# A change to a kernel

A Trainium2 kernel in raw Bass. Each change is traced through the code before it is run; then its result is given, and at the end why.

## The inputs

From the reference program:

~~~python
D_MODEL = 1024
BATCH = 1
SEQ = 512
DEPTH = 2
HEAD_DIM = 64
N_HEADS = D_MODEL // HEAD_DIM
MOBA_HEADS = N_HEADS // 4
DIL_HEADS = N_HEADS - MOBA_HEADS
SB_HEAD_DIM = 128
SB_HEADS = D_MODEL // SB_HEAD_DIM
MOBA_BLOCK = 256
MOBA_TOPK = 3
DILATED_PAIRS = ((128, 1), (512, 4), (2048, 16))
Q_BLOCK = 128
SB_GROUP_BLOCKS = 8
SB_CUM = 64
FFN_DIM = ((8 * D_MODEL // 3 + 127) // 128) * 128
CONV_WIDTH = 3
ROPE_THETA = 10000.0
LN_EPS = 1e-5
N_EVEN = (DEPTH + 1) // 2
N_ODD = DEPTH // 2
DEEPNORM_ALPHA = (2 * DEPTH) ** 0.25
DEEPNORM_BETA = (8 * DEPTH) ** -0.25
kernel_name = "hybrid_moba_dilated_stickbreak_convffn"
_drawn_inputs = setup_inputs
def setup_inputs(seed: int = 0) -> dict:
    key = jax.random.key(seed)
    ks = jax.random.split(key, 20)
    D, F = D_MODEL, FFN_DIM
    sd = D ** -0.5
    def qkv_weight(k0, n):
        a, b, c = jax.random.split(k0, 3)
        wq = jax.random.normal(a, (n, D, D), jnp.float32) * sd
        wk = jax.random.normal(b, (n, D, D), jnp.float32) * sd
        wv = jax.random.normal(c, (n, D, D), jnp.float32) * sd * DEEPNORM_BETA
        return jnp.concatenate([wq, wk, wv], axis=-1)
    return {
        "x": jax.random.normal(ks[0], (BATCH, SEQ, D), jnp.float32),
        "w_qkv_ab": qkv_weight(ks[1], N_EVEN),
        "w_o_ab": jax.random.normal(ks[2], (N_EVEN, D, D), jnp.float32) * sd * DEEPNORM_BETA,
        "w_qkv_c": qkv_weight(ks[3], N_ODD),
        "w_o_c": jax.random.normal(ks[4], (N_ODD, D, D), jnp.float32) * sd * DEEPNORM_BETA,
        "ln_mix_g": 1.0 + 0.02 * jax.random.normal(ks[5], (DEPTH, D), jnp.float32),
        "ln_mix_b": 0.02 * jax.random.normal(ks[6], (DEPTH, D), jnp.float32),
        "w_up": jax.random.normal(ks[7], (DEPTH, D, 2 * F), jnp.float32) * sd * DEEPNORM_BETA,
        "conv_w": jax.random.normal(ks[8], (DEPTH, CONV_WIDTH, 2 * F), jnp.float32) * CONV_WIDTH ** -0.5,
        "conv_b": 0.01 * jax.random.normal(ks[9], (DEPTH, 2 * F), jnp.float32),
        "w_down": jax.random.normal(ks[10], (DEPTH, F, D), jnp.float32) * F ** -0.5 * DEEPNORM_BETA,
        "ln_ffn_g": 1.0 + 0.02 * jax.random.normal(ks[11], (DEPTH, D), jnp.float32),
        "ln_ffn_b": 0.02 * jax.random.normal(ks[12], (DEPTH, D), jnp.float32),
    }
def setup_inputs(seed=0):
    import zlib
    import numpy as np
    out = dict(_drawn_inputs(seed))
    spreads = {}
    factors = {'conv_b': 29.443}
    for name, (base, spread) in spreads.items():
        noise = np.random.default_rng([zlib.crc32(name.encode()), seed]).standard_normal(out[name].shape)
        drawn = base * np.exp(spread * noise) if base else spread * noise
        out[name] = __import__('jax').numpy.asarray(drawn.astype(out[name].dtype))
    for name, factor in factors.items():
        out[name] = (out[name] * factor).astype(out[name].dtype)
    return out
~~~

## The kernel

This version passes the check below. Parts that the changes do not touch are left out, as marked.

~~~python
from contextlib import ExitStack
from itertools import chain
import concourse.bass as bass
from concourse import mybir
F32 = mybir.dt.float32
F32R = mybir.dt.float32r
ACT = mybir.ActivationFunctionType
ALU = mybir.AluOpType
P = 128
S, D, DEPTH = 512, 1024, 2
F = ((8 * D // 3 + 127) // 128) * 128
KD = D // P
KF = F // P
NT = S // P
# ... lines 15 to 45 left out
def build(nc, x_in, xt_in, w_stream, ident_in, rope_in, mask_in, tri_in, conv_in, ln_in, out):
    ctx = ExitStack()
    with ctx:
        def sb(name, shape, dt=F32, stack=ctx):
            return stack.enter_context(nc.sbuf_tensor(name, shape, dt))
        def sem(name):
            return ctx.enter_context(nc.semaphore(name))
        bank = [ctx.enter_context(nc.psum_tensor(f"bank{b}", [P, 512], F32)) for b in range(8)]
# ... lines 54 to 58 left out
        xt_hi = sb("xt_hi", [P, KD, S], F32R)
        xt_lo = sb("xt_lo", [P, KD, S], F32R)
# ... lines 61 to 67 left out
        x = sb("x", [P, NT, D])
# ... lines 69 to 81 left out
        stat = sb("stat", [P, NT, 10])
        with ExitStack() as st:
            v_all = sb("v_all", [P, NT, D], stack=st)
            v_pos = [sb(f"v_pos{s}", [P, NT, P], stack=st) for s in range(2)]
            probs_t = [sb(f"probs_t{h}", [P, NT, S], stack=st) for h in range(2)]
# ... lines 87 to 111 left out
        with ExitStack() as st:
            sb("below_x_raw", [P, KF - 4, S], stack=st)
            x_raw = sb("x_raw", [P, 2, KD, P], stack=st)
# ... lines 115 to 130 left out
        xt_full = [sem(f"xt_full{p}") for p in range(NT)]
# ... lines 132 to 153 left out
        both = "q_mm q_ok k_ok s_mm p_ok t_mm tev_a tev_v v_pos pv ot_hi ot_lo "
        A = [Phase("a0", both + "q_cp k_cp q_sw k_sw q_m k_m s_rd ex rc p_ok1"),
             Phase("a1", both + "zm ab e1 ln sp sc rr")]
        N = [Phase(f"n{i}", "rows sum mean sq lv y0 va nt mulg xn") for i in range(2 * DEPTH)]
        T = [Phase(f"t{i}", "mm hi lo" if i else "hi hi_v lo") for i in range(2 * DEPTH)]
# ... lines 159 to 164 left out
            def at(self, n, count):
                return self.by[n], self.l * self.each[n] + count
        both_halves = {n: sem(f"w_{n}") for n in Half.each}
        U = W = [Half(both_halves, l) for l in range(DEPTH)]
# ... lines 169 to 183 left out
        def _(sp):
            sp.dma_start(w_raw[0][:, 0:UNIT], w_stream[0, :, 0:UNIT]).then_inc(first_full, 16)
            for p in range(1, NT):
# ... lines 187 to 196 left out
            def load_after(c):
                l, m = (c - 2) // PER_LAYER, (c - 2) % PER_LAYER - AT_UP - FIRST
                if 0 <= m < NW:
                    sp.wait_ge(*W[l].at("lo_p", 5 * m + 5))
# ... lines 201 to 212 left out
            for c in range(2, ahead):
                load(c)
                if c == 2:
                    swaps(0)
                    sp.wait_ge(T[0]["lo"], NT)
                    for t in range(NT):
# ... lines 219 to 227 left out
            for t in range(NT - 1):
                if t < 2:
                    sp.wait_ge(N_LAST["shifted"], t + 1)
                else:
                    sp.wait_ge(N[-1]["xn"], 1)
                sp.dma_start(out[t * P:(t + 1) * P, :], x[:, t, :]).then_inc(out_done, 16)
            for g in range(2):
                part = slice(g * HALF, (g + 1) * HALF)
                sp.wait_ge(N[-1]["xn"], 2 + g)
                sp.dma_start(out[(NT - 1) * P:NT * P, part], x[:, NT - 1, part]).then_inc(out_done, 16)
            sp.wait_ge(out_done, 16 * (NT + 1))
        @block.gpsimd
        def _(pool):
# ... lines 241 to 251 left out
            def q_sum(slot, i):
# ... lines 253 to 255 left out
                pool.tensor_tensor(qa_raw[slot][:, :], qc[:, :], qs[:, :], ALU.add).then_inc(a["q_m"], 1)
# ... lines 257 to 261 left out
            for l in range(DEPTH):
# ... lines 263 to 273 left out
                        pool.wait_ge(even_full, 32)
                        q_cos(0)
                        q_sum(0, 0)
                    if (l, c) == (0, 2):
                        q_rest(0, 0)
                for sname in ("act", "dve"):
                    pool.wait_ge(V[l][sname], NT)
                def take_values(j, it=0):
                    pool.tensor_copy(v_pos[j % 2][:, :, :], v_all[:, :, bass.ds((2 * it + j) * P, P)])\
                        .then_inc(A[l]["v_pos"], 1)
                def even_position(j, it=0, last=False):
                    a, i = A[0], 2 * it + j
                    n, after = (j + 1) % 2, i + 1
                    pool.wait_ge(a["p_ok"], 4 * i + 2)
                    rest(b + AT_QK + 2 + j, it, (1,))
                    q_cos(after)
                    pool.wait_ge(a["p_ok"], 4 * i + 3)
                    q_sum(n, after)
                    take_values(j + 1, it)
                    q_rest(n, after)
                    if not last:
                        pool.wait_ge(a["k_ok"], after + 1)
                        rest(b + AT_QK + 3 + j, it, (0,))
                def odd_position(j, it=0):
                    pool.wait_ge(w_used, b + AT_QK + 2 * it + j + 1)
                    take_values(j, it)
                    if j < NPOS - 1:
                        rest(b + AT_QK + 2 + j, it)
                if l == 0:
                    take_values(0)
                    rest(b + AT_QK + 2, 0, (0,))
                    even_position(0)
                    with pool.Fori(0, 2) as it:
                        even_position(1, it)
                        even_position(2, it)
                    even_position(1, 2)
                    even_position(2, 2, True)
                else:
                    with pool.Fori(0, 3) as it:
                        odd_position(0, it)
                        odd_position(1, it)
                    odd_position(6)
                    odd_position(7)
                pool.wait_ge(lo_ready, 2 * whole(b + AT_O + 1) + 1)
                rest(b + AT_O + 1, 0, (1,))
                if l:
                    rest(b + AT_O + 2)
                else:
                    pool.wait_ge(lo_ready, 2 * whole(b + AT_O + 3))
                rest(b + AT_O + 3)
# ... lines 324 to 333 stand in the diff
                    pool.tensor_tensor(t_lo[:, row, :, part], t_raw[:, row, :, part],
                                       t_hi[:, row, :, part].bitcast(F32), ALU.subtract).then_inc(w["tl_p"], 1)
                def w_rest(m, e, src):
                    s, part = operand(l, e)
                    pool.wait_ge(*w.at("hi", 7 * m + HEADS.index(e) + 1))
                    pool.tensor_tensor(w_lo[s][:, part], src, w_hi[s][:, part].bitcast(F32),
                                       ALU.subtract).then_inc(w["lo_p"], 1)
                def gate(f):
                    pool.wait_ge(*u.at("sg", f + 1))
# ... lines 343 to 351 stand in the diff
                    t_rest(T4, j, 4 * j + 4)
                for m in range(NW):
                    raw = w_raw[(b + AT_UP + FIRST + m) % 2]
                    if m:
                        w_rest(m, W11, raw[:, 0:Q])
                    w_rest(m, SUM_Q, qs_raw[m % 2][:, 0, :])
                    if m:
                        gate(m)
                    w_rest(m, W22, raw[:, 2 * Q:3 * Q])
                    w_rest(m, SUM_1, qs_raw[m % 2][:, 1, :])
                    if not m:
                        gate(m)
                    w_rest(m, W12, raw[:, Q:2 * Q])
                gate(KF - 2)
                rest(b + AT_DN)
                gate(KF - 1)
                for c in range(b + AT_DN + 1, b + PER_LAYER):
                    rest(c)
            for t in range(2):
                pool.wait_ge(N_LAST["scaled"], t + 1)
                pool.tensor_tensor(x[:, t, :], x[:, t, :], shift[:, :], ALU.add).then_inc(N_LAST["shifted"], 1)
        @block.scalar
        def _(act):
            def heads(c, it=0, used=True):
                act.wait_ge(raw_full[c % 2], filled(c, it))
                if used:
                    act.wait_ge(w_used, c + 2 * it - 1)
                act.activation(w_hi[slot(c)][:, :], w_raw[c % 2][:, :], ACT.Copy).then_inc(hi_ready, 2)
            def unit_heads(c, used):
                act.wait_ge(raw_full[c % 2], filled(c, 0))
                if used:
                    act.wait_ge(w_used, c - 1)
                for u in range(2):
                    part = slice(u * UNIT, (u + 1) * UNIT)
                    act.activation(w_hi[slot(c)][:, part], w_raw[c % 2][:, part], ACT.Copy).then_inc(hi_ready, 1)
            def load_gain(i):
                for row, dst in ((0, gain), (1, shift)):
                    act.dma_start(dst[:, :], ln_in[i, row:row + 1, :].broadcast_to([P, D])).then_inc(gb_full, 16)
            def xt_heads(i, t):
                act.wait_ge(T[i]["mm"], t + 1)
                for g in range(2):
# ... lines 393 to 398 stand in the diff
                act.activation(ln_junk[:, :], x[:, t, :], ACT.Square, bias=stat[:, t, 2:3],
                               accum_out=stat[:, t, 3:4]).then_inc(n["sq"], 1)
                act.wait_ge(n["sq"], t + 1)
                act.activation(stat[:, t, 4:5], stat[:, t, 3:4], ACT.Ln, bias=eps[:, 0:1],
                               scale=4.0 / D).then_inc(n["lv"], 1)
                act.wait_ge(n["lv"], t + 1)
                act.activation(stat[:, t, 5:6], stat[:, t, 4:5], ACT.Exp, scale=-0.5).then_inc(n["y0"], 1)
            def values(l):
                for t in range(NT):
                    if t < NT - 1:
                        act.wait_ge(V[l]["rows"], t + 1)
                    else:
                        act.wait_ge(w_used, l * PER_LAYER + AT_QK + 1)
                    act.activation(v_all[:, t, 0:HALF], bank[2 * t][:, :], ACT.Copy).then_inc(V[l]["act"], 1)
            def turn_out(a, j, g, dense):
                act.wait_ge(a["t_mm"], g + 1)
                act.activation(probs_t[0][:, 0:j + 1, j * P:(j + 1) * P],
                               bank[turn_bank(j, dense)][:, 0:(j + 1) * P].rearrange("p (k q) -> p k q", q=P),
                               ACT.Copy).then_inc(a["tev_a"], 1)
            def out_heads(a, i, slot, dense=True):
                act.wait_ge(a["pv"], i + 1)
                act.activation(a_hi[:, bass.ds(i, 1), :],
                               out_bank(slot, dense)[:, :].rearrange("p (a q) -> p a q", a=1),
                               ACT.Copy).then_inc(a["ot_hi"], 1)
            def query_copied(i):
                a = A[0]
                act.wait_ge(a["q_mm"], i + 1)
                act.activation(qc[:, :], bank[0][:, :], ACT.Copy, scale=-MOBA_SCALE).then_inc(a["q_cp"], 1)
            def q_heads(s, i):
                a = A[0]
                act.wait_ge(a["q_m"], 4 * i + 3)
                act.activation(qa_hi[s][:, :], qa_raw[s][:, :], ACT.Copy).then_inc(a["q_m"], 1)
            def k_heads(s, i):
                a = A[0]
                act.wait_ge(a["k_m"], 4 * i + 3)
                act.activation(ka_hi[s][:, :], ka_raw[s][:, :], ACT.Copy).then_inc(a["k_m"], 1)
            def even_body(b, c, it, dense, before, early):
                a = A[0]
                i = c + 2 * it
                def exps(qi):
                    L = (qi + 1) * P
                    for h in range(2):
                        act.wait_ge(a["s_rd"], 8 * i + 2 * qi + h + 1)
                        e, m = probs[h][qi % 2][:, 0:L], sm[:, h, qi % 2, :]
                        act.activation(e, e, ACT.Exp, bias=m[:, 0:1], scale=-1.0,
                                       accum_out=m[:, 1:2]).then_inc(a["ex"], 1)
                def divide(qi):
                    e = probs[1][qi % 2][:, 0:(qi + 1) * P]
                    act.wait_ge(a["rc"], 8 * i + 2 * qi + 2)
                    act.activation(e, e, ACT.Copy, scale=sm[:, 1, qi % 2, 2:3]).then_inc(a["p_ok1"], 1)
                def turned(n):
                    act.wait_ge(a["t_mm"], 3 * i + n + 1)
                    if n == 0:
                        act.activation(probs_t[1][:, 0, 0:2 * P], bank[5][:, 0:2 * P], ACT.Copy)
                        act.activation(probs_t[1][:, 1, P:2 * P], bank[5][:, 2 * P:3 * P],
                                       ACT.Copy).then_inc(a["tev_a"], 1)
                    else:
                        act.activation(probs_t[1][:, 0:n + 2, (n + 1) * P:(n + 2) * P],
                                       bank[5][:, 0:(n + 2) * P].rearrange("p (k q) -> p k q", q=P),
                                       ACT.Copy).then_inc(a["tev_a"], 1)
# ... lines 459 to 467 left out
                if dense:
                    act.wait_ge(w_used, b + AT_QK + i + 2)
                    act.activation(kc[:, :], bank[1][:, :], ACT.Copy).then_inc(a["k_cp"], 1)
# ... lines 471 to 481 left out
            def odd_body(b, c, it, dense, before, early):
# ... lines 483 to 509 left out
                if dense:
                    act.wait_ge(a["q_mm"], i + 2)
                    act.activation(qa[(c + 1) % 2][:, :], bank[0][:, :], ACT.Copy,
# ... lines 513 to 515 left out
                if dense:
                    act.wait_ge(w_used, b + AT_QK + i + 2)
                    act.activation(ka[(c + 1) % 2][:, :], bank[1][:, :], ACT.Copy).then_inc(a["k_ok"], 1)
# ... lines 519 to 523 left out
            def piece_heads(p):
                act.wait_ge(xt_full[p], 16)
                act.activation(xt_piece(xt_hi, p), turned_x(p), ACT.Copy).then_inc(T[0]["hi"], 1)
            act.wait_ge(first_full, 16)
            act.activation(w_hi[0][:, 0:HALF], w_raw[0][:, 0:HALF], ACT.Copy).then_inc(first_head, 1)
            piece_heads(0)
            act.activation(w_hi[0][:, HALF:UNIT], w_raw[0][:, HALF:UNIT], ACT.Copy).then_inc(hi_ready, 1)
            act.wait_ge(raw_full[0], 16)
            act.activation(w_hi[0][:, UNIT:2 * UNIT], w_raw[0][:, UNIT:2 * UNIT], ACT.Copy).then_inc(hi_ready, 1)
# ... lines 533 to 537 left out
            for l in range(DEPTH):
                b = l * PER_LAYER
                if l == 0:
# ... lines 541 to 543 left out
                    act.activation(kc[:, :], bank[1][:, :], ACT.Copy).then_inc(a["k_cp"], 1)
                    body = even_body
                else:
                    a = A[1]
                    act.wait_ge(a["q_mm"], 1)
                    act.activation(qa[0][:, :], bank[0][:, :], ACT.Copy, scale=SB_SCALE).then_inc(a["q_ok"], 1)
                    act.wait_ge(w_used, b + 1)
                    act.activation(ka[0][:, :], bank[1][:, :], ACT.Copy).then_inc(a["k_ok"], 1)
# ... lines 552 to 586 left out
                w, u = W[l], U[l]
                for i, after in ((2 * l, b + AT_O + 4), (2 * l + 1, b + PER_LAYER)):
                    if i % 2:
                        def chunk_heads(c, it=0, used=True):
# ... lines 591 to 594 left out
                            act.activation(a_hi[:, 2 * (c % 2):2 * (c % 2) + 2, :],
                                           h_all[:, bass.ds(2 * j, 2), :], ACT.Copy).then_inc(DN[l]["a_hi"], 1)
# ... lines 597 to 606 left out
                        def t_head(row, j, src, seen):
                            act.wait_ge(*w.at("ts", seen))
                            act.activation(t_hi[:, row, :, j * P:(j + 1) * P], src, ACT.Copy).then_inc(w["th"], 1)
                        def w_head(e, src):
                            s, part = operand(l, e)
                            act.activation(w_hi[s][:, part], src, ACT.Copy).then_inc(w["hi"], 1)
# ... lines 613 to 617 left out
                        def keep_first(n, again=True):
# ... lines 619 to 621 left out
                            act.activation(for_gates[:, 0, :], bank[4][:, 0:TOK], ACT.Copy).then_inc(w["cp"], 1)
# ... lines 623 to 629 left out
                        def up_body(c, it, first=False, again=True):
# ... lines 631 to 642 left out
                            act.activation(bank[6][:, :], raw[:, 0:Q], ACT.Copy).then_inc(w["a6"], 1)
# ... lines 644 to 674 left out
                        for j in range(2):
                            act.wait_ge(T[i]["lo"], 2 * j + 5)
                            act.activation(t_raw[:, T3, :, j * P:(j + 1) * P],
                                           bank[4 + 2 * j][:, :].rearrange("p (k q) -> p k q", k=4),
                                           ACT.Copy).then_inc(w["tc"], 1)
# ... lines 680 to 689 left out
                        value_in(0, 0)
                        up_body(0, 0, True)
                        up_body(1, 0, again=False)
                        for it in range(1, NW // 2):
                            up_body(0, it)
                            up_body(1, it)
                        last = NW - 1
                        keep_first(last)
                        silu(KF - 2, 0)
                        down_first = b + AT_DN
                        act.wait_ge(raw_full[down_first % 2], filled(down_first, 0))
                        for g in range(2):
                            act.wait_ge(*w.at("p", 6 * last + 2 * g + 2))
                            part = slice(g * UNIT, (g + 1) * UNIT)
                            act.activation(w_hi[slot(down_first)][:, part], w_raw[down_first % 2][:, part],
                                           ACT.Copy).then_inc(hi_ready, 1)
                            chunk_heads(g, used=False)
                        value_combined(last, 1)
                        act.wait_ge(w_used, down_first)
                        heads(down_first + 1, used=False)
                        gate_combined(last, 1)
                        act.wait_ge(*w.at("lo_p", 5 * NW))
                        load_gain(i)
                        silu(KF - 1, 1)
                        act.preload_act_table_set("natural_log_exp_and_others")
                        chunk_heads(2)
                        heads(b + AT_DN + 2)
                        with act.Fori(0, 3) as it:
                            for j in (1, 2):
                                heads(b + AT_DN + 2 + j, it)
                                chunk_heads(j + 2, it)
                        heads(b + AT_DN + 9)
                        chunk_heads(9)
                        unit_heads(b + AT_DN + 10, l < DEPTH - 1)
                        chunk_heads(10)
                        if l < DEPTH - 1:
                            heads(after, used=False)
                    if i == 2 * DEPTH - 1:
                        def scaled(t):
                            act.wait_ge(N[i]["nt"], 2 * t + 2)
                            act.wait_ge(N[i]["mulg"], t + 1)
                            act.activation(x[:, t, :], product(i, t), ACT.Copy,
                                           scale=stat[:, t, 8:9]).then_inc(N_LAST["scaled"], 1)
                        norm_stats(i, 0)
                        norm_stats(i, 1)
                        scaled(0)
                        scaled(1)
                        norm_stats(i, 2)
                        norm_stats(i, 3)
                    else:
# ... lines 740 to 747 stand in the diff
                        xt_heads(i + 1, 2)
                        if i % 2 == 0:
                            act.preload_act_table(ACT.Silu)
                            first = after + FIRST
                            s, part = operand(l, W11)
                            act.wait_ge(raw_full[first % 2], filled(first, 0))
                            act.wait_ge(w_used, after)
                            act.activation(w_hi[s][:, part], w_raw[first % 2][:, 0:Q], ACT.Copy).then_inc(w["hi"], 1)
                        xt_heads(i + 1, 3)
                        if i % 2:
                            act.wait_ge(N[i]["xn"], NT)
                            load_gain(i + 1)
        @block.vector
        def _(dve):
            def xt_rests(i, t):
                for g in range(2):
                    dve.wait_ge(T[i]["hi"], 2 * t + g + 1)
                    part = xt_hi[:, 4 * g:4 * g + 4, t * P:(t + 1) * P]
                    dve.tensor_tensor(xt_lo[:, 4 * g:4 * g + 4, t * P:(t + 1) * P],
                                      bank[2 * t + g][:, :].rearrange("p (k q) -> p k q", k=4),
                                      part.bitcast(F32), ALU.subtract).then_inc(T[i]["lo"], 1)
            def norm_sum(i, t, halves=(0, 1)):
                n = N[i]
                for g in halves:
                    if (i, t, g) == (0, 0, 0):
                        dve.wait_ge(x_full, 16 * NT)
                    if t < NT - 1 or g == 0 and i == 2 * DEPTH - 1:
                        dve.wait_ge(n["rows"], t + 1)
                    else:
                        dve.wait_ge(w_used, i // 2 * PER_LAYER + (PER_LAYER if i % 2 else AT_UP))
                    dve.scalar_tensor_tensor(out=x[:, t, g * HALF:(g + 1) * HALF],
                                             in0=x[:, t, g * HALF:(g + 1) * HALF], scalar=ALPHA,
                                             in1=bank[2 * t + g][:, :], op0=ALU.mult, op1=ALU.add,
                                             accum_out=stat[:, t, g:g + 1]).then_inc(n["sum"], 1)
                if halves[-1] == 0:
                    return
                dve.wait_ge(n["sum"], 2 * t + 2)
                dve.tensor_scalar(stat[:, t, 2:3], stat[:, t, 0:1], stat[:, t, 1:2], -1.0 / D,
                                  ALU.add, ALU.mult).then_inc(n["mean"], 1)
            def norm_mul(i, t):
                n = N[i]
                dve.wait_ge(n["mean"], t + 1)
                if t == 0:
                    dve.wait_ge(gb_full, 32 * (i + 1))
                elif i < 2 * DEPTH - 1:
                    dve.wait_ge(n["xn"], t)
                elif t >= 2:
                    dve.wait_ge(N_LAST["scaled"], t - 1)
                dve.scalar_tensor_tensor(out=product(i, t), in0=x[:, t, :], scalar=stat[:, t, 2:3],
                                         in1=gain[:, :], op0=ALU.add, op1=ALU.mult).then_inc(n["mulg"], 1)
            def norm_root(i, t):
                n = N[i]
                v, y0, w, r = (stat[:, t, k:k + 1] for k in (6, 5, 7, 8))
                dve.wait_ge(n["sq"], t + 1)
                dve.tensor_scalar(v, stat[:, t, 3:4], -4.0 / D, -4 * EPS, ALU.mult, ALU.add).then_inc(n["va"], 1)
                dve.wait_ge(n["va"], t + 1)
                dve.wait_ge(n["y0"], t + 1)
                dve.scalar_tensor_tensor(out=w, in0=y0, scalar=v, in1=y0, op0=ALU.mult,
                                         op1=ALU.mult).then_inc(n["nt"], 1)
                dve.wait_ge(n["nt"], 2 * t + 1)
                dve.scalar_tensor_tensor(out=r, in0=w, scalar=3.0, in1=y0, op0=ALU.add,
                                         op1=ALU.mult).then_inc(n["nt"], 1)
            def norm_out(i, t, parts=(slice(0, D),)):
                n = N[i]
                dve.wait_ge(n["nt"], 2 * t + 2)
                dve.wait_ge(n["mulg"], t + 1)
                for part in parts:
                    dve.scalar_tensor_tensor(out=x[:, t, part], in0=product(i, t)[:, part],
                                             scalar=stat[:, t, 8:9], in1=shift[:, part], op0=ALU.mult,
                                             op1=ALU.add).then_inc(n["xn"], 1)
            def norm(i):
                norm_sum(i, 0)
                norm_mul(i, 0)
                norm_sum(i, 1)
                norm_root(i, 0)
                norm_out(i, 0)
                norm_mul(i, 1)
# ... lines 825 to 830 stand in the diff
                norm_root(i, 2)
                norm_out(i, 2)
                norm_sum(i, 3)
                norm_mul(i, 3)
                norm_root(i, 3)
                norm_out(i, 3)
                xt_rests(i + 1, 2)
                xt_rests(i + 1, 3)
            def norm_last(i):
                for t in range(NT - 1):
                    norm_sum(i, t)
                    norm_mul(i, t)
                    if t < 2:
                        norm_root(i, t)
                norm_sum(i, 3, (0,))
                norm_root(i, 2)
                norm_sum(i, 3, (1,))
                norm_out(i, 2)
                norm_mul(i, 3)
                norm_root(i, 3)
                norm_out(i, 3, (slice(0, HALF), slice(HALF, D)))
            def rope_k_cos(a, s, i):
                dve.wait_ge(a["k_cp"], i + 1)
                dve.tensor_tensor(ka_raw[s][:, :], kc[:, :], rope[:, 0, :], ALU.mult).then_inc(a["k_m"], 1)
            def rope_k_sin(a, s, i):
                dve.wait_ge(a["k_sw"], 32 * (i + 1))
                dve.tensor_tensor(ks[:, :], ks[:, :], rope[:, 1, :], ALU.mult).then_inc(a["k_m"], 1)
                dve.wait_ge(a["k_m"], 4 * i + 2)
                dve.tensor_tensor(ka_raw[s][:, :], ka_raw[s][:, :], ks[:, :], ALU.add).then_inc(a["k_m"], 1)
            def k_rest(a, s, i):
                dve.wait_ge(a["k_m"], 4 * i + 4)
                dve.tensor_tensor(ka_lo[s][:, :], ka_raw[s][:, :], ka_hi[s][:, :].bitcast(F32),
                                  ALU.subtract).then_inc(a["k_ok"], 1)
            def turn_out(a, j, h, b, g):
                dve.wait_ge(a["t_mm"], g + 1)
                dve.tensor_copy(probs_t[h][:, 0:j + 1, j * P:(j + 1) * P],
                                bank[b][:, 0:(j + 1) * P].rearrange("p (k q) -> p k q", q=P))\
                    .then_inc(a["tev_v"], 1)
            def out_rests(a, i, par, dense=True):
                dve.wait_ge(a["ot_hi"], i + 1)
                dve.tensor_tensor(a_lo[:, bass.ds(i, 1), :],
                                  out_bank(par, dense)[:, :].rearrange("p (a q) -> p a q", a=1),
                                  a_hi[:, bass.ds(i, 1), :].bitcast(F32), ALU.subtract).then_inc(a["ot_lo"], 1)
            def step_rest(c, u):
                part = slice(u * UNIT, (u + 1) * UNIT)
                dve.wait_ge(lo_ready, 2 * whole(c) + u)
                dve.wait_ge(hi_ready, 2 * whole(c) + u + 1)
                dve.tensor_tensor(w_lo[slot(c)][:, part], w_raw[c % 2][:, part], w_hi[slot(c)][:, part].bitcast(F32),
                                  ALU.subtract).then_inc(lo_ready, 1)
            def even_body(c, it, dense, before, kind):
                a, i = A[0], c + 2 * it
                def bounds(qi):
# ... lines 883 to 885 left out
                    for h in range(2):
                        dve.memset(sm[:, h, qi % 2, 3:4], 0.0)
                        dve.tensor_tensor_reduce(probs[h][qi % 2][:, 0:L], bank[2 + h][:, at:at + L],
                                                 masks[:, kind, S - L:S], 1.0, 3e38, ALU.add, ALU.min,
# ... lines 890 to 930 left out
            def odd_body(c, it, dense, before, kind):
                a, i = A[1], c + 2 * it
                def mask_diagonal(j):
                    dve.wait_ge(a["s_mm"], 4 * i + j + 1)
                    z = bank[2 + j % 2][:, j * P:(j + 1) * P]
                    dve.tensor_tensor(z, z, tri[:, :], ALU.add).then_inc(a["zm"], 1)
                def break_stick(j):
# ... lines 938 to 940 left out
                    dve.scalar_tensor_tensor(out=e[:, 0:L], in0=z, scalar=0.0, in1=e[:, 0:L],
                                             op0=ALU.max, op1=ALU.add).then_inc(a["sp"], 1)
                    dve.wait_ge(a["sp"], g + 1)
                    back = e[:, L - 1::-1]
                    dve.tensor_tensor_scan(r[:, L - 1::-1], back, back, 0.0, ALU.add,
# ... lines 946 to 964 left out
            def piece_rest(p, heads, count):
                dve.wait_ge(T[0][heads], count)
                dve.tensor_tensor(xt_piece(xt_lo, p), turned_x(p), xt_piece(xt_hi, p).bitcast(F32),
                                  ALU.subtract).then_inc(T[0]["lo"], 1)
# ... lines 969 to 974 left out
            dve.tensor_copy(xt_piece(xt_hi, 1), turned_x(1)).then_inc(T[0]["hi_v"], 1)
# ... lines 976 to 981 left out
            for l in range(DEPTH):
# ... lines 983 to 992 left out
                for t in range(NT):
                    if t < NT - 1:
# ... lines 995 to 1007 left out
                w, u, b = W[l], U[l], l * PER_LAYER
                def convolve(ps, acc, f, tile, begin, mid, end):
                    dve.wait_ge(*u.at(begin, f + 1))
                    dve.scalar_tensor_tensor(out=acc[:, 1:S], in0=ps[:, 0:S - 1],
                                             scalar=tap(l, tile, 1), in1=acc[:, 1:S],
                                             op0=ALU.mult, op1=ALU.add).then_inc(u[mid], 1)
                    dve.wait_ge(*u.at(mid, f + 1))
                    dve.scalar_tensor_tensor(out=acc[:, 2:S], in0=ps[:, 0:S - 2],
                                             scalar=tap(l, tile, 0), in1=acc[:, 2:S],
                                             op0=ALU.mult, op1=ALU.add).then_inc(u[end], 1)
# ... lines 1018 to 1021 left out
                def tokens_mixed(j):
# ... lines 1023 to 1028 left out
                    dve.tensor_tensor(t_raw[:, T1, :, part], low, x_raw[:, j, 0:4, :],
# ... lines 1030 to 1033 left out
                    dve.tensor_tensor(t_raw[:, T4, :, part], x_raw[:, j, 4:8, :], high, ALU.add).then_inc(w["ts"], 1)
# ... lines 1035 to 1046 left out
                def gates_combined(n, par):
# ... lines 1048 to 1050 left out
                    combine(both, both, for_gates[:, :, :], ALU.add)
                def early_products(n):
                    dve.wait_ge(*w.at("p", 6 * n + 3))
                    dve.wait_ge(*w.at("cp", n + 1))
                    combine(with_sixth[:, :], bank[5][:, right], for_gates[:, 0, :], ALU.add)
                    dve.wait_ge(*w.at("cb", 5 * n + 1))
                    combine(with_seventh[:, :], bank[5][:, left], with_sixth[:, :], ALU.subtract)
                def values_combined(n, par):
# ... lines 1059 to 1063 left out
                    combine(both, both, with_seventh[:, None, :].broadcast_to([P, 2, TOK]), ALU.add)
                def first_sums(m, c, it, again):
# ... lines 1066 to 1070 left out
                    for n in range(2):
                        dve.tensor_tensor(qs_raw[c % 2][:, n, :], raw[:, 2 * n * Q:(2 * n + 1) * Q],
                                          raw[:, 3 * Q:4 * Q], ALU.add).then_inc(w["qs"], 1)
                def second_sum(m, c):
                    dve.wait_ge(*w.at("a6", m + 1))
                    dve.wait_ge(*w.at("qs", 2 * m + 2))
                    dve.tensor_tensor(bank[6][:, :], bank[6][:, :], qs_raw[c % 2][:, 1, :], ALU.add).then_inc(w["s"], 1)
                def fourth_sum(m, c):
                    dve.wait_ge(*w.at("s", 2 * m + 1))
                    dve.tensor_tensor(bank[7][:, :], bank[6][:, :], w_raw[(b + AT_UP + FIRST + c) % 2][:, Q:2 * Q],
                                      ALU.add).then_inc(w["s"], 1)
# ... lines 1082 to 1135 left out
        def _(pe):
            def turn_x(i, t):
                pe.wait_ge(N[i - 1]["xn"], t + 1)
# ... lines 1139 to 1141 left out
                mm.then_inc(T[i]["mm"], 1)
            def row_tiles(steps, a, first_chunk, last, rows, visits, before=None, partial=False):
# ... lines 1144 to 1146 left out
                for v, (t, m, gs, us) in enumerate(visits):
# ... lines 1148 to 1152 left out
                    for u in us:
# ... lines 1154 to 1156 left out
                        lo = a[1][:, at + u, t * P:(t + 1) * P]
                        first = first_chunk and m == 0 and u == 0
                        end = last and m == len(steps) - 1 and u == 1
                        for n, (lhs, w) in enumerate(((hi, w_hi), (hi, w_lo), (lo, w_hi))):
# ... lines 1161 to 1170 left out
            one_step = [(t, 0) for t in range(NT)]
# ... lines 1172 to 1176 left out
            def col_unit(c, it, u, out_bank, tile_done, half=None, part=slice(None)):
# ... lines 1178 to 1180 left out
                for k in range(KD):
                    at = slice(u * UNIT + k * P, u * UNIT + (k + 1) * P)
                    todo += [(w_hi[s][:, at], xt_hi[:, k, tok]), (w_hi[s][:, at], xt_lo[:, k, tok]),
                             (w_lo[s][:, at], xt_hi[:, k, tok])]
# ... lines 1185 to 1191 left out
            def first_columns(c, bank0, signal, i, meanwhile):
                for half in range(2):
                    pe.wait_ge(T[i]["lo"], 4 * half + 3)
                    for unit in range(2):
                        for n, _ in enumerate(col_unit(c, 0, unit, bank[bank0 + unit], signal, half)):
                            if (unit, n) == (0, 3 * KD // 2 - 1):
                                pe.wait_ge(T[i]["lo"], 4 * half + 4)
# ... lines 1199 to 1204 left out
            def first_projection():
                def passes(unit, kind, *pieces):
                    w, xs = (w_lo if kind == "w" else w_hi)[0], xt_lo if kind == "x" else xt_hi
# ... lines 1208 to 1212 left out
                t = T[0]
# ... lines 1214 to 1219 left out
                pe.wait_ge(t["lo"], 1)
# ... lines 1221 to 1224 left out
                pe.wait_ge(t["lo"], 2)
# ... lines 1226 to 1235 left out
                pe.wait_ge(t["lo"], 3)
# ... lines 1237 to 1242 left out
                pe.wait_ge(t["lo"], NT)
# ... lines 1244 to 1251 left out
            def even_position(b, c, it, dense, early=False, filler=(), first=False):
# ... lines 1253 to 1282 left out
                def weigh(*tiles):
# ... lines 1284 to 1295 left out
                    if tiles[-1] == NT - 1:
# ... lines 1297 to 1318 left out
            def odd_position(b, c, it, dense, early=False, filler=(), first=False):
# ... lines 1320 to 1341 left out
                def weigh(*tiles):
# ... lines 1343 to 1352 left out
                    if qi == NT - 1:
# ... lines 1354 to 1359 left out
                for j in range(NT):
# ... lines 1361 to 1364 left out
                    if j + 2 < NT:
# ... lines 1366 to 1372 left out
                fill(share[NT])
# ... lines 1374 to 1382 left out
            for l in range(DEPTH):
                b = l * PER_LAYER
                def turning(i):
                    def before(t, n, g):
                        if t == NT - 1:
                            turn_x(i, n)
                    return before
                def first_v(t, *_):
                    if t >= 2 and l:
                        pe.wait_ge(T[2 * l]["lo"], 2 * t + 2)
# ... lines 1393 to 1399 left out
                v_first = row_tiles([(b + AT_V, 0, 0)], (xt_hi, xt_lo), True, False, None,
# ... lines 1401 to 1410 left out
                for c in range(1, N_V):
                    row_steps([(b + AT_V + c, 0, 2 * c)], (xt_hi, xt_lo), False, c == N_V - 1, V[l]["rows"],
# ... lines 1413 to 1416 left out
                pe.wait_ge(V[l]["act"], NT)
                pe.wait_ge(V[l]["dve"], NT)
# ... lines 1419 to 1446 left out
                with pe.Fori(0, 2) as it:
                    position(b, 1, it, True, True)
                    position(b, 2, it, True, True)
                position(b, 5, 0, True, True)
                position(b, 6, 0, True, filler=outputs(beside[0], True))
                position(b, 7, 0, False, filler=outputs(beside[1], True))
                for _ in outputs(rest, False):
                    pass
                row_steps(out_steps[2:], (a_hi, a_lo), False, True, N[2 * l]["rows"], end,
                          turning(2 * l + 1))
                w, u = W[l], U[l]
                low, high = slice(0, 4), slice(4, 8)
                left, right = slice(0, TOK), slice(TOK, S)
                def x_part(k, tokens):
                    return xt_hi[:, k, tokens], xt_lo[:, k, tokens]
                def t_part(row):
                    return t_hi[:, row, :, :], t_lo[:, row, :, :]
                def product(e, tokens, out):
                    s, part = operand(l, e)
                    for k in range(4):
                        at = slice(part.start + k * P, part.start + (k + 1) * P)
                        for v, (lhs, rhs) in enumerate(((w_hi, tokens[0]), (w_hi, tokens[1]), (w_lo, tokens[0]))):
                            mm = pe.matmul(out, lhs[s][:, at], rhs[:, k, :], start=(k, v) == (0, 0),
                                           stop=(k, v) == (3, 2))
                    mm.then_inc(w_used if e == SUM_4 else w["p"], 1)
                def up_body(c, it, first=False, again=True):
                    n, par = c + 2 * it, c % 2
                    gates, values = bank[2 * par], bank[2 * par + 1]
                    pe.wait_ge(*w.at("lo_p", 5 * n + 1))
                    if first:
                        pe.wait_ge(*w.at("tl_v", 4))
                    if again:
                        pe.wait_ge(*w.at("cp", n))
                    product(W11, x_part(low, left), bank[4][:, left])
                    pe.wait_ge(*w.at("lo_p", 5 * n + 2))
                    if first:
                        pe.wait_ge(*w.at("tl_p", 4))
                    if again:
                        pe.wait_ge(*w.at("cb", 5 * n - 3))
                    product(SUM_Q, t_part(T3), bank[5][:, left])
                    pe.wait_ge(*w.at("lo_v", 2 * n + 1))
                    product(SUM_2, t_part(T2), bank[5][:, right])
                    pe.wait_ge(*w.at("lo_p", 5 * n + 3))
                    pe.wait_ge(*u.at("vc", n + 1))
                    product(W22, t_part(T4), values[:, left])
                    pe.wait_ge(*w.at("lo_p", 5 * n + 4))
                    product(SUM_1, t_part(T1), values[:, right])
                    pe.wait_ge(*w.at("lo_p", 5 * n + 5))
                    pe.wait_ge(*u.at("gc", n + 1))
                    product(W12, x_part(high, left), gates[:, left])
# ... lines 1497 to 1502 stand in the diff
                up_half(1, 0)
                up_half(1, 1)
                up_body(0, 0, True, False)
                up_body(1, 0)
                with pe.Fori(1, NW // 2) as it:
                    up_body(0, it)
                    up_body(1, it)
                def down(pairs, first, last):
                    steps = [(b + AT_DN + c, it, 2 * (c % 2)) for c, it in pairs]
                    turn = turning(2 * l + 2) if last and l < DEPTH - 1 else None
                    def chunk(t, n, g):
                        if turn:
                            turn(t, n, g)
                        if first and t == 0:
                            pe.wait_ge(*u.at("vc", KF - 1))
                            pe.wait_ge(*u.at("gc", KF - 1))
                        if first and t == 2:
                            pe.wait_ge(*w.at("cb", 5 * NW - 3))
                        if first and t == 1:
                            pe.wait_ge(*u.at("vc", KF))
                            pe.wait_ge(*u.at("gc", KF))
                        if t == 0:
                            c, it = pairs[n]
                            pe.wait_ge(DN[l]["a_lo"], c + 2 * it + 1)
                    row_steps(steps, (a_hi, a_lo), first, last, N[2 * l + 1]["rows"],
                              (last_two if l < DEPTH - 1 else last_four) if last else
                              one_step[:1] + one_step[2:] + one_step[1:2] if first else one_step, chunk)
                down([(0, 0)], True, False)
                with pe.Fori(0, 4) as it:
                    down([(1, it)], False, False)
                    down([(2, it)], False, False)
                down([(9, 0), (10, 0)], False, True)
def launch_arrays(x, w_qkv_ab, w_o_ab, w_qkv_c, w_o_c, ln_mix_g, ln_mix_b,
                  w_up, conv_w, conv_b, w_down, ln_ffn_g, ln_ffn_b):
    import numpy as np
    def columns(w, tiles):
        w = w.reshape(KD, P, -1, P)
        return np.stack([w[:, :, t, :].transpose(1, 0, 2).reshape(P, D) for t in tiles])
    def steps(units):
        return np.ascontiguousarray(units.reshape(-1, 2, P, UNIT).transpose(0, 2, 1, 3)).reshape(-1, P, 2 * UNIT)
    stream = []
    for l in range(DEPTH):
        order = [0, 2, 3, 4, 5, 6, 7, 1] if l == 0 else list(range(NPOS))
        w_qkv, w_o = (w_qkv_ab[0], w_o_ab[0]) if l == 0 else (w_qkv_c[0], w_o_c[0])
        q, k, v = (w_qkv[:, n * D:(n + 1) * D] for n in range(3))
        v = v.reshape(D, NPOS, P)[:, order].reshape(KD, P, D)
        o = w_o.reshape(NPOS, P, D)[order]
        if l == 0:
            q, k = (w.reshape(D, 16, 2, 32).transpose(0, 1, 3, 2).reshape(D, D) for w in (q, k))
        qk = np.stack([columns(q, order), columns(k, order)], axis=1)
        up = np.stack([columns(w_up[l], range(KF)), columns(w_up[l], range(KF, 2 * KF))], axis=1)
        up[FIRST:, 1] = np.roll(up[FIRST:, 1], Q, axis=-1)
# ... lines 1555 to 1560 left out
    ang = (np.arange(S, dtype=np.float32)[:, None] * inv[None, :]).T
# ... lines 1562 to 1570 left out
    return {
        "x_in": x.reshape(S, D), "xt_in": f32(x.reshape(S, NT, 2, P).transpose(1, 3, 2, 0).reshape(NT, P, D)),
# ... lines 1573 to 1587 left out
~~~

## The check

Each version is built for the chip and then run in the instruction-level simulator with its race detector on. The run must end, and the outputs must be finite and agree with the reference within bounds. A version can fail by a data race, a semaphore race, a deadlock, NaN or inf, wrong values, a read of memory that it has not written, or a refusal by the build. The simulator fills memory that was never written with NaN and refuses most reads of bytes that still belong to an earlier tile. The race detector takes semaphore waits and drains, with what follows from them, as order. Queue order serves between TensorE's matmuls and transposes, except in the row-tile case below; on another engine it does not order a compute instruction's write after an earlier compute instruction's read, whatever the distance. It also counts as data races, when nothing orders them, two engines on one PSUM bank and 32-partition quadrant, reads included; two matmuls from different row tiles of one tiling mode into one bank and quadrant; and two Pool instructions in which different Q7 cores both read or both write the same 16 partitions, the cores being counted from each operand's start partition. A wait on an engine's compute instruction covers its earlier compute instructions. Most reads of SBUF or PSUM bytes last written under another tensor's name are refused, padding included.

## Change 1, to the kernel above

~~~diff
--- before.py
+++ after.py
@@ -324,10 +324,6 @@
                 rest(b + AT_UP)
                 rest(b + AT_UP + 1)
                 w, u = W[l], U[l]
-                def token_sum(j):
-                    pool.wait_ge(T[2 * l + 1]["lo"], 2 * j + 2)
-                    pool.tensor_tensor(x_raw[:, j, :, :], xt_hi[:, :, j * P:(j + 1) * P].bitcast(F32),
-                                       xt_lo[:, :, j * P:(j + 1) * P].bitcast(F32), ALU.add).then_inc(w["x"], 1)
                 def t_rest(row, j, seen):
                     part = slice(j * P, (j + 1) * P)
                     pool.wait_ge(*w.at("th", seen))
@@ -343,9 +339,6 @@
                     pool.wait_ge(*u.at("vc", f + 1))
                     pool.tensor_tensor(h_all[:, f, :], sig[f % 2][:, :], cv[f % 2][:, :],
                                        ALU.mult).then_inc(u["h"], 1)
-                pool.wait_ge(N[2 * l]["xn"], NT)
-                token_sum(0)
-                token_sum(1)
                 w_rest(0, W11, w_raw[(b + AT_UP + FIRST) % 2][:, 0:Q])
                 for j in range(2):
                     t_rest(T3, j, 4 * j + 1)
@@ -393,6 +386,11 @@
                     act.activation(xt_hi[:, 4 * g:4 * g + 4, t * P:(t + 1) * P],
                                    bank[2 * t + g][:, :].rearrange("p (k q) -> p k q", k=4),
                                    ACT.Copy).then_inc(T[i]["hi"], 1)
+            def keep_whole(l, t):
+                for g in range(2):
+                    kept = act.activation(x_raw[:, t, 4 * g:4 * g + 4, :],
+                                          bank[2 * t + g][:, :].rearrange("p (k q) -> p k q", k=4), ACT.Copy)
+                kept.then_inc(W[l]["x"], 1)
             def norm_stats(i, t):
                 n = N[i]
                 act.wait_ge(n["mean"], t + 1)
@@ -740,8 +738,13 @@
                         norm_stats(i, 0)
                         norm_stats(i, 1)
                         xt_heads(i + 1, 0)
+                        if i % 2 == 0:
+                            keep_whole(l, 0)
                         xt_heads(i + 1, 1)
                         norm_stats(i, 2)
+                        if i % 2 == 0:
+                            act.wait_ge(T[i + 1]["lo"], 4)
+                            keep_whole(l, 1)
                         act.wait_ge(w_used, after - 1)
                         heads(after + 1, used=False)
                         norm_stats(i, 3)
@@ -825,6 +828,8 @@
                 norm_root(i, 1)
                 norm_out(i, 1)
                 norm_sum(i, 2)
+                if i % 2 == 0:
+                    dve.wait_ge(*W[i // 2].at("x", 1))
                 xt_rests(i + 1, 0)
                 xt_rests(i + 1, 1)
                 norm_mul(i, 2)
@@ -1497,6 +1502,7 @@
                     pe.wait_ge(*w.at("lo_v", 2 * n + 2))
                     product(SUM_4, x_part(high, right), gates[:, right])
                 def up_half(half, unit):
+                    pe.wait_ge(*w.at("x", 2))
                     for _ in col_unit(b + AT_UP + 1, 0, unit, bank[2 + unit], U[l]["g_mm"], half):
                         pass
                 first_columns(b + AT_UP, 0, U[l]["g_mm"], 2 * l + 1, lambda unit: up_half(0, unit))
~~~

### Trace

1. The hunks in order.
- Pool: `token_sum` goes. It wrote `x_raw[:, j]` from `xt_hi` and `xt_lo`, waiting `T[2l+1]["lo"]` at 2 and 4, and it incremented `w["x"]`.
- Pool: `pool.wait_ge(N[2 * l]["xn"], NT)` and the two calls go.
- ACT: new `keep_whole(l, t)`, two Copies from banks 2t and 2t+1 into `x_raw[:, t]`, with one increment of `W[l]["x"]`.
- ACT: for even i, `keep_whole(l, 0)` after `xt_heads(i + 1, 0)`. `keep_whole(l, 1)` comes after `norm_stats(i, 2)` and a wait for `T[i+1]["lo"]` at 4.
- DVE: for even i, a wait for x at 1 before `xt_rests(i + 1, 0)`.
- PE: `up_half` first waits for x at 2.

2. Legality and shape. `bank[2 * t + g][:, :].rearrange("p (k q) -> p k q", k=4)` is [128, 4, 128] in fp32. The target `x_raw[:, t, 4 * g:4 * g + 4, :]` is [128, 4, 128] in F32. ScalarE may read PSUM and write SBUF, and the Trainium skill's ScalarE page has copy present in every table set, so no set between Ln and Exp matters. For t = 0 the banks are 0 and 1, for t = 1 they are 2 and 3. The k order is that of `xt_heads`: bank 2t holds k 0..3, bank 2t+1 holds k 4..7. Every element of `x_raw` ([P, 2, KD, P]) is written, under its own name.

3. Do the values match? `x_raw` was hi + lo, with lo = bank - hi. It is now the bank itself, which is the same number up to rounding.

4. Counts of x. The old code added one per `token_sum`, two per layer; the new one adds one per `keep_whole`, also two. `at(n, count)` gives `l * each + count`, and the old producer and its consumer required each = 2. At l = 0 the DVE wait is 1 and PE's is 2. At l = 1 they are 3 and 4. Only ACT increments now. The increment sits on the g = 1 Copy, and a wait on it covers the g = 0 Copy.

5. Banks 0 and 1, tile 0. The writer is `turn_x(2l+1, 0)`, ending in `T["mm"]` = 1, which `xt_heads` waits for with `act.wait_ge(T[i]["mm"], t + 1)`. ACT then reads them twice, in `xt_heads` and in `keep_whole(l, 0)`. Could DVE's `xt_rests(i + 1, 0)` read bank 0 at the same time? Its own wait, hi at 1, would allow that, but `dve.wait_ge(*W[i // 2].at("x", 1))` comes in front, so DVE begins only when both kept Copies have ended. PE next writes bank 0 in `first_columns`, after `pe.wait_ge(T[i]["lo"], 4 * half + 3)`, that is lo at 3. That increment belongs to `xt_rests(i+1, 1)`, g = 0, and covers the earlier DVE instructions and, through x, ACT's Copies. Bank 1 follows from unit 1, later still.

6. Banks 2 and 3, tile 1. ACT's `xt_heads(i + 1, 1)` gives hi 3 and 4; DVE's `xt_rests(i + 1, 1)` waits for each and gives lo 3 and 4. Bank 2 could see DVE's g = 0 beside ACT's g = 1 Copy, but that one is on bank 3. `keep_whole(l, 1)` waits for `T[i + 1]["lo"]` at 4, so DVE has finished with both banks. PE writes bank 2 or 3 next in `up_half`. Its former protection through lo at 4 no longer covers ACT's second read, and the new wait for x at 2 stands at the head of the function, before `col_unit`. It serves both halves and both units. `first_columns` itself has `bank0` = 0 and units 0 and 1, so it never reaches banks 2 and 3. The remaining turns, tiles 2 and 3, use banks 4 to 7. `norm_sum(i, 2)` reads 4 and 5, `norm_sum(i, 3)` 6 and 7. No pair remains.

7. Do these waits make a cycle? DVE order: `norm_out(i, 1)`, `norm_sum(i, 2)`, wait for x 1, `xt_rests` 0 and 1, `norm_mul(i, 2)`. ACT order: `xt_heads` 0, kept 0, `xt_heads` 1, `norm_stats(i, 2)`, wait for lo 4, kept 1, `heads(after + 1)`.
- x 1 needs mm 1, which needs xn 1, given by `norm_out(i, 0)`, already issued on DVE.
- hi 4 needs mm 2, which needs xn 2, given by `norm_out(i, 1)`, earlier than DVE's new wait.
- `norm_stats(i, 2)` needs mean 3, given by `norm_sum(i, 2)`, in front of the wait. Its other waits, `sq` and `lv`, are ACT's own increments.
- lo 4 needs hi 4, which ACT has issued before.
- PE's x 2 needs that chain only: nothing in it waits for a tile 2 or 3 turn or a matmul of `first_columns`. `rows` at 3 comes from the output projection ahead of `first_columns`.
- `heads(after + 1)` is now behind lo 4. DVE's path to lo 4 does not read that chunk; Pool's `rest(b + AT_UP + 1)` does, and only `up_half` uses that.
The chain ends in each layer.

8. What did the removed Pool waits order besides the sums? The next Pool instruction is `w_rest(0, W11, ...)`. It waits for `hi` at 1 of the layer; ACT gives that after `act.wait_ge(raw_full[first % 2], filled(first, 0))` and `act.wait_ge(w_used, after)`. The first covers the arrival of `w_raw`, the second PE's reads of the old `w_lo` bytes. `t_rest` waits for `th`, which ACT gives after `ts`; DVE gives `ts` in `tokens_mixed`, after the whole of `norm`. `gate` waits for `vc`, later still. So Pool can run earlier only up to waits that carry the order themselves.

9. Bytes under `x_raw`. `below_x_raw` is 18 * 512 * 4 = 36,864 bytes, and `x_raw` takes the next 8192. In the attention stack, `v_all` (16,384), `v_pos` (4096) and `probs_t` (16,384) end at 36,864 too, so `x_raw` lies on buffers declared in lines left out. ACT writes it now while norm tiles 2 and 3 are under way, earlier than xn at NT. Attention users are finished: ACT has waited for `mean`, after `norm_sum`, after `rows` from PE's output projection, which consumes `a_hi` and `a_lo` of every position. The one question is where `ln_junk` and the single `product` buffer of norms below the last lie, as they stay in use after `keep_whole(l, 0)`. Their declarations are not printed, so this cannot be closed on printed lines; no printed line puts them there. The removed xn wait would also fit a wish to keep Pool off the port shared with DVE.

10. Readers of `x_raw`. `tokens_mixed(j)` reads `x_raw[:, j, 0:4, :]` on DVE; its waits are left out and unchanged. A cross-engine producer was there before, with the same count. For layer 1, the overwrite of `x_raw` follows the layer 0 reads through DVE's later `mean` increments. Removing Pool's reads of `xt_hi` and `xt_lo` only takes away accesses.

11. Weighing. Every new access to the shared banks has a wait on both sides, the counts hold in both layers, and no cycle appears. The riskiest new access is ACT's second read of banks 2 and 3, against DVE's rests and PE's `up_half`; `act.wait_ge(T[i + 1]["lo"], 4)` and `pe.wait_ge(*w.at("x", 2))` close it. The leftover doubt is an unseen alias of `x_raw` with a norm buffer, which would show as a race. A pass is expected.

Verdict before the run: it passes the check (chance of passing: 83 in 100).

### Result

The version passed the check. It also gave the right result on a Trainium2 chip.

## Why change 1 passed

A near version failed with a data race:

~~~text
PsumBankConflict: PSUM bank conflict (core 0): Activation READ(bank0) and the earlier DVE READ(bank0) both use PSUM bank 0, partitions 0-31, and nothing orders them: the earlier instruction is DVE instruction #396 and engine Activation is only synchronized with DVE instructions through #392.
Prior Instruction I-3886 : DVE TensorTensor wait:S[t1_hi]>=1 out=[dt.float32r@xt_lo_set:[[4096, 128], [512, 4], [1, 128]]] in=[dt.float32@bank0_set:[[512, 128], [1, 512]], dt.float32@xt_hi_set:[[4096, 128], [512, 4], [1, 128]]] op=AluOpType.subtract  update:S[t1_lo]++1
[cut]
~~~

From that version to this one:

~~~diff
--- before.py
+++ after.py
@@ -739,9 +739,11 @@
                         norm_stats(i, 1)
                         xt_heads(i + 1, 0)
-                        xt_heads(i + 1, 1)
                         if i % 2 == 0:
                             keep_whole(l, 0)
+                        xt_heads(i + 1, 1)
+                        norm_stats(i, 2)
+                        if i % 2 == 0:
+                            act.wait_ge(T[i + 1]["lo"], 4)
                             keep_whole(l, 1)
-                        norm_stats(i, 2)
                         act.wait_ge(w_used, after - 1)
                         heads(after + 1, used=False)
@@ -827,4 +829,6 @@
                 norm_out(i, 1)
                 norm_sum(i, 2)
+                if i % 2 == 0:
+                    dve.wait_ge(*W[i // 2].at("x", 1))
                 xt_rests(i + 1, 0)
                 xt_rests(i + 1, 1)
@@ -1499,7 +1503,7 @@
                     product(SUM_4, x_part(high, right), gates[:, right])
                 def up_half(half, unit):
+                    pe.wait_ge(*w.at("x", 2))
                     for _ in col_unit(b + AT_UP + 1, 0, unit, bank[2 + unit], U[l]["g_mm"], half):
                         pass
-                pe.wait_ge(*w.at("x", 2))
                 first_columns(b + AT_UP, 0, U[l]["g_mm"], 2 * l + 1, lambda unit: up_half(0, unit))
                 up_half(1, 0)
~~~

The easiest break is bank 0, which ACT now reads twice: in `xt_heads(i + 1, 0)` and in `keep_whole(l, 0)`. DVE's `xt_rests(i + 1, 0)` reads it too, and its own wait, `hi` at 1, is met by ACT's first Copy. What holds ACT's second read apart is `dve.wait_ge(*W[i // 2].at("x", 1))`, since `x` rises only on the second Copy of each `keep_whole`.

The near version had no such line. Its message gives DVE's half: `wait:S[t1_hi]>=1`, subtract, `bank0_set` into `xt_lo_set`, which is `xt_rests(1, 0)` with g = 0. The Activation half is not named. It is likely `keep_whole(0, 0)`, because the `xt_heads` read comes before the `hi` that DVE waited for. ACT was synchronized with DVE only through #392, short of #396.

Hunk 1 adds the mirror order for banks 2 and 3: `act.wait_ge(T[i + 1]["lo"], 4)` puts ACT's kept Copies after DVE's rests. Before PE's overwrite, `lo` at 3 carries `x` at 1 for banks 0 and 1, and `up_half` waits for `x` at 2.

The message supplies the rule for this pair of reads. The Trainium skill's PSUM page has the same hazard measured on trn2, ScalarE read against VectorE read included.

The trace in hindsight. Step 5 decided it: it asked whether DVE could read bank 0 beside ACT's second read and closed that with the `x` wait, the order the near version lacked. Step 6 closed banks 2 and 3 by `lo` at 4 and `x` at 2.

The counts recompute: `lo` 3 is tile 1, g = 0, and 16,384 + 4096 + 16,384 = 36,864 bytes.

Step 7 leaned on the left-out bodies of `rest` and `row_tiles`, step 8 on the unseen `HEADS`, step 10 on the unseen waits of `tokens_mixed`. Step 9 left open where `ln_junk` and `product` lie; the pass shows no race there in the simulator. Step 11 ranked banks 2 and 3 riskiest, while the near run met bank 0.

To carry over. When ACT gains a second read of a PSUM bank after the increment that releases DVE to read it, check for a wait that separates the two reads, one way or the other, and then for one ahead of PE's next write.
